# Transformer layer with gated attention branches and a mixture of experts

A Trainium2 kernel in Tile, and a series of changes to it. Each change is traced through the code, then its result is given.

The kernel runs gated attention branches into `x1`, routes the tokens, and then works through 32 experts as 16 pairs in `pair_step`, with a `For_i` loop after pair `MIDP` for experts that have more than 64 tokens. Each pair gathers its tokens with selection matmuls, runs `up`, `hidden`, `turn` and `down`, and its result is added back into `x1` by `combine` during the next pair's step, or in `last_sums` for the last pair. Apart from a few early pieces, expert weights stream through four rings of SBUF tiles, and `bank3` divides the eight PSUM banks among the tags `gu`, `dn`, `xgp`, `ht` and `cb`. The PE order of the pair steps is fixed by `manual_schedule`; on the other engines ready work may be reordered, and the framework inserts every semaphore. A tile takes its slot at its first write and gives it back after its last access, so slot counts decide what may be live together.

## The inputs

The reference program's inputs, by name, type and shape:

~~~text
x: float32 [1, 512, 1024]
mem: float32 [1, 256, 1024]
w_in: float32 [1, 1024, 5632]
w_mem_kv: float32 [1, 1024, 512]
rel_bias: float32 [32, 6]
w_br_moba: float32 [1, 384, 1024]
w_br_sb: float32 [1, 384, 1024]
w_br_mem: float32 [1, 256, 1024]
w_out: float32 [1, 1024, 1024]
ln1_g: float32 [1, 1024]
ln1_b: float32 [1, 1024]
w_router_group: float32 [1, 1024, 4]
b_router_group: float32 [1, 4]
w_router_expert: float32 [1, 1024, 32]
b_router_expert: float32 [1, 32]
w_gate: float32 [1, 32, 1024, 512]
w_up: float32 [1, 32, 1024, 512]
w_down: float32 [1, 32, 512, 1024]
ln2_g: float32 [1, 1024]
ln2_b: float32 [1, 1024]
~~~

## The kernel

This version passes the check below. Parts that the changes do not touch are left out, as marked.

~~~python
import math
from contextlib import ExitStack
import numpy as np
import concourse.bass as bass
import concourse.tile as tile
from concourse import mybir
from concourse._compat import with_exitstack
from concourse.masks import make_identity
F32 = mybir.dt.float32
F32R = mybir.dt.float32r
BF16 = mybir.dt.bfloat16
I32 = mybir.dt.int32
U32 = mybir.dt.uint32
AF = mybir.ActivationFunctionType
ALU = mybir.AluOpType
AX = mybir.AxisListType
PSUM = bass.MemoryType.PSUM
DRAM = bass.MemoryType.DRAM
P = 128
S = 512
D = 1024
KT = D // P
TT = S // P
NE = 32
FE = 512
ALPHA = 2.0 ** 0.25
EPS = 1e-5
NEG = -1e30
N_EARLY = 7
WB, LOOK = 2, 1
F_M, F_A, F_B = 3.9, 3.9, 3.9
H = (slice(0, 64), slice(64, 128))
RA, RB, RC, RD = 6, 4, 4, 2
HALF = 2048
MIDP = 8
CW = 184
BIG = 8192.0
SHARED = ((1, 0), (1, 1), (2, 0), (2, 1))
XTB = 2
HTB = 1
FIRST = (2, 1)
OUT = ((0, 0), (0, 1), (1, 0), (1, 1), (2, 0), (3, 0), (2, 1), (3, 1))
ORDER = "G0 G1 T0 G2 L0 T1 G30 L1 R0 G31 A0 T2 L2 T3 R1 L3 R2 A1 R3 A2 A3"
@with_exitstack
def layer(ctx, tc, xT, xn, memT, w_qk, w_v, w_mk, w_mv, w_g, w_o, rb, oh, ln, wr, br,
          we, cst, out):
    nc = tc.nc
    ve, sc, pe, gp = nc.vector, nc.scalar, nc.tensor, nc.gpsimd
    def pool(name, bufs=1, space=None, side=None, waits=None):
        kw = dict(name=name, bufs=bufs)
        if waits is not None:
            kw["reuse_waits"] = waits
        if space is not None:
            kw["space"] = space
        if side is not None:
            kw["side"] = side
        return tc.tile_pool(**kw)
    cpool = ctx.enter_context(pool("const"))
    ident = cpool.tile([P, P], F32, name="ident")
    make_identity(nc, ident)
    sc.preload_act_table_set("natural_log_exp_and_others")
    def after(ins, first):
        tc.add_manual_dep(ins.ins, first.ins.name, mybir.DependencyInfo(mybir.DependencyClass.NoSync, mybir.DependencyReason.DATA),
                          reason="order")
# ... lines 65 to 74 left out
    xh = xp.tile([P, KT, S], F32R, name="xh")
    xl = xp.tile([P, KT, S], F32R, name="xl")
    yh = yp.tile([P, KT, S], F32R, name="yh")
    yl = yp.tile([P, KT, S], F32R, name="yl")
    vm = xp.tile([P, 2, 256], F32, name="vm")
    km = [[xp.tile([P, 256], F32R, name=f"km{i}{j}") for j in range(2)] for i in range(2)]
    identb = cpool.tile([P, P], BF16, name="identb")
    ve.tensor_copy(identb, ident)
    maskb = cpool.tile([P, P], BF16, name="maskb")
    def split(dst_h, dst_l, src, eng=None):
        if eng is ve:
            ve.tensor_copy(dst_h, src)
        else:
            sc.copy(dst_h, src)
        (gp if eng is gp else ve).tensor_tensor(out=dst_l, in0=src, in1=dst_h.bitcast(F32), op=ALU.subtract)
    def bank(tag):
        return ps.tile([P, 512], F32, name=tag, tag=tag, bufs={"pj": 3, "z": 4, "y": 1}[tag])
    def wload(src, cols=1024, keep=None, parts=1):
        raw = wp.tile([P, 1024], F32, name="wraw", tag="wraw", bufs=3)
        if keep is not None:
            h, l = (keep.tile([P, 1024], F32R, name=f"wo{i}", tag=f"wo{i}", bufs=4) for i in "hl")
        else:
            h = wp.tile([P, 1024], F32R, name="wh", tag="wh", bufs=WB)
            l = wp.tile([P, 1024], F32R, name="wl", tag="wl", bufs=WB)
        for i in range(parts):
            r = slice(i * cols // parts, (i + 1) * cols // parts)
            jobs.last = nc.sync.dma_start(raw[:, r], src[:, r])
            split(h[:, r], l[:, r], raw[:, r], None if keep is None else gp)
        return h, l
    def mm3(o, pairs, start=True, stop=True):
        n = len(pairs)
        for i, (lh, ll, rh, rl) in enumerate(pairs):
            pe.matmul(o, lh, rh, start=start and i == 0, stop=False)
            pe.matmul(o, ll, rh, start=False, stop=False)
            pe.matmul(o, lh, rl, start=False, stop=stop and i == n - 1)
    class Jobs:
        def __init__(self):
            self.jobs, self.pos, self.gen, self.loaded = [], 0, None, {}
        def add(self, name, src, body, cols=1024):
            self.jobs.append((name, src, cols, body))
        def load(self, i, parts=1):
            if i < len(self.jobs) and i not in self.loaded:
                self.loaded[i] = wload(self.jobs[i][1], self.jobs[i][2], parts=parts)
# ... lines 118 to 130 left out
        def fill(self, us):
            while us > 0:
                c = self.step()
                if c is None:
                    return
                us -= c
        def finish(self, name):
            last = max(i for i, j in enumerate(self.jobs) if j[0] == name)
            while self.pos <= last:
                self.step()
    jobs = Jobs()
    def proj_T(rhs_h, rhs_l, n, done):
        def body(w):
            o = bank("pj")
            for k in range(0, KT, 2):
                mm3(o[:, :n], [(w[0][:, j * P:(j + 1) * P], w[1][:, j * P:(j + 1) * P], rhs_h[:, j, :], rhs_l[:, j, :])
                               for j in (k, k + 1)], start=k == 0, stop=k == KT - 2)
                yield 6 * max(n, 256) / 512 * 0.216
            done(o)
        return body
    def put_q(res):
        def done(o):
            for a in range(2):
                qh = ap.tile([P, S], F32R, name="qh", tag="qh", bufs=4)
                ql = ap.tile([P, S], F32R, name="ql", tag="ql", bufs=4)
                own, oth = H[a], H[1 - a]
                sc.mul(qh[own], o[own], 0.125)
                ve.scalar_tensor_tensor(out=ql[own], in0=o[own], scalar=0.125, in1=qh[own].bitcast(F32),
                                        op0=ALU.mult, op1=ALU.subtract)
                ve.tensor_copy(qh[oth], qh[own].bitcast(F32))
                ve.tensor_copy(ql[oth], ql[own].bitcast(F32))
                res.append((qh, ql))
        return done
    def put_k(res, n=S, dst=None):
        def done(o):
            for a in range(2):
                kk = ap.tile([P, S], F32R, name="kk", tag="kk", bufs=4) if dst is None else dst[a]
                sc.copy(kk[H[a], :n], o[H[a], :n])
                res.append(kk)
            for a in range(2):
                own, oth = H[a], H[1 - a]
                ve.tensor_tensor(out=res[a][oth, :n], in0=o[own, :n], in1=res[a][own, :n].bitcast(F32), op=ALU.subtract)
        return done
# ... lines 174 to 176 left out
            def body(w):
                for t in (2 * s, 2 * s + 1):
                    if c == 0:
                        acc[t] = bank("pj")
                    mm3(acc[t][:, :384],
                        [(xh[:, 2 * c + j, t * P:(t + 1) * P], xl[:, 2 * c + j, t * P:(t + 1) * P],
                          w[0][:, j * 384:(j + 1) * 384], w[1][:, j * 384:(j + 1) * 384]) for j in range(2)],
                        start=c == 0, stop=c == 3)
                    if c == 3:
                        sc.copy(v[:, t, :], acc[t][:, :384])
                    yield 0.98
# ... lines 188 to 191 left out
    def put_y(i, yps):
        sc.copy(yh[:, i, :], yps)
        ve.tensor_tensor(out=yl[:, i, :], in0=yps, in1=yh[:, i, :].bitcast(F32), op=ALU.subtract)
    last_exp = [None]
    class Soft:
        def __init__(self, q, k, v, vcol, ytile, i, bias):
            self.q, self.k, self.v, self.vcol, self.ytile, self.i, self.bias = q, k, v, vcol, ytile, i, bias
            self.w = 256 if bias is None else (i + 1) * P
        def scores(self):
            i, w = self.i, self.w
            n = max(w, 256)
            self.p = []
            for a in range(2):
# ... lines 205 to 207 left out
                s_ = ap.tile([P, S], F32, name="s_", tag="s_", bufs=4)
                st = ap.tile([P, 4], F32, name="st", tag="st", bufs=6)
# ... lines 210 to 218 left out
        def turn(self):
            w = self.w
            self.pT = []
            for a in range(2):
                tp = bank("z")
                for j in range(w // P):
                    pe.transpose(tp[:, j * P:(j + 1) * P], self.p[a][:, j * P:(j + 1) * P], ident)
                pT = ap.tile([P, 512], F32, name="pT", tag="pT", bufs=6)
                sc.copy(pT[:, :w], tp[:, :w])
                self.pT.append(pT)
        def values(self):
            i, n = self.i, self.w // P
            if i == 0:
                ycur[0] = bank("y")
            for j in range(n):
                for a in range(2):
                    pe.matmul(ycur[0][H[a], i * P:(i + 1) * P], self.v[:, j, self.vcol + a * 64:self.vcol + a * 64 + 64],
                              self.pT[a][:, j * P:(j + 1) * P], start=j == 0, stop=j == n - 1)
            if i == TT - 1:
                put_y(self.ytile, ycur[0])
    ycur = [None]
    pipe = []
    def advance(unit, us):
        pipe.insert(0, unit)
        if unit is not None:
            unit.scores()
        if len(pipe) > 1 and pipe[1] is not None:
            pipe[1].turn()
        if len(pipe) > 2:
            u = pipe.pop()
            if u is not None:
                u.values()
        jobs.fill(us)
    class Stick(Soft):
        def scores(self):
# ... lines 254 to 256 left out
            for a in range(2):
# ... lines 258 to 261 left out
                keep = ap.tile([P, S], F32, name="keep", tag="keep", bufs=3)
                s_ = ap.tile([P, S], F32, name="s_", tag="s_", bufs=4)
# ... lines 264 to 271 left out
    mh = mp.tile([P, KT, 256], F32R, name="mh")
    ml = mp.tile([P, KT, 256], F32R, name="ml")
    accm = {}
    def mem_v(c):
        def body(w):
            for t in range(2):
                if c == 0:
                    accm[t] = bank("pj")
                mm3(accm[t][:, :256], [(mh[:, 4 * c + j, t * P:(t + 1) * P], ml[:, 4 * c + j, t * P:(t + 1) * P],
                                        w[0][:, j * 256:(j + 1) * 256], w[1][:, j * 256:(j + 1) * 256])
                                       for j in range(4)], start=c == 0, stop=c == 1)
                if c == 1:
                    sc.copy(vm[:, t, :], accm[t][:, :256])
                yield 1.3
# ... lines 286 to 293 left out
    for c in range(2):
        raw = mp.tile([P, 1024], F32, name="mraw", tag="mraw", bufs=2)
# ... lines 296 to 304 left out
    for k2 in range(4):
        if k2 == 2:
            jobs.load(4)
        raw = mp.tile([P, 1024], F32, name="xraw", tag="xraw", bufs=4)
        nc.sync.dma_start(raw, xT[:, k2 * 1024:(k2 + 1) * 1024])
        split(xh[:, 2 * k2:2 * k2 + 2, :], xl[:, 2 * k2:2 * k2 + 2, :], raw.rearrange("p (k t) -> p k t", t=S),
              None if k2 % 2 else gp)
    jobs.finish("mem")
    tmpt = mp.tile([P, P], F32, name="tmpt")
# ... lines 314 to 319 left out
    zero = ap.tile([P, S], F32, name="zero")
    ve.memset(zero, 0.0)
    va = ap.tile([P, TT, 384], F32, name="va")
    vb = ap.tile([P, TT, 384], F32, name="vb")
    gts = {}
    def add_gate(n):
        def done(o):
            t = gpool.tile([P, S], F32, name="gt", tag="gt", bufs=N_EARLY)
            after(sc.activation(out=t, in_=o, func=AF.Sigmoid), last_exp[0])
            gts[n] = t
        jobs.add(f"g{n}", w_g[n // 3 * 4 + n % 3], proj_T(xh, xl, S, done))
# ... lines 331 to 343 left out
    def bias():
        ve.memset(rbt[32:33, :], 1.0)
        sc.dma_start(rbt[0:32, :], rb)
        sc.dma_start(oht, oh)
        pb = bank("z")
        pe.matmul(pb[0:6, 0:384], rbt, oht, start=True, stop=True)
        ve.tensor_copy(vrow, pb[0:6, 0:384])
        sc.dma_start(scr, vrow)
        sc.dma_start(bh[:, :, 0:256], bass.AP(scr.tensor, scr.offset, [[1, P], [384, 6], [1, 256]]))
        sc.dma_start(far, scr[:, 382:383].rearrange("h c -> c h").to_broadcast([P, 6]))
        gp.tensor_copy(bh[:, :, 256:512], far.unsqueeze(2).to_broadcast([P, 6, 256]))
    bstk = ExitStack()
    biasp = bstk.enter_context(pool("bias", side="right"))
    bh = biasp.tile([P, 6, S], F32, name="bh")
    dp = bstk.enter_context(pool("dscr", space=DRAM))
    rbt = biasp.tile([33, 6], F32, name="rbt")
    oht = biasp.tile([33, 384], F32, name="oht")
    vrow = biasp.tile([6, 384], F32, name="vrow")
    far = biasp.tile([P, 6], F32, name="far")
    scr = dp.tile([6, 384], F32, name="scr")
# ... lines 364 to 387 left out
    x1 = x1pool.tile([P, TT, D], F32, name="x1")
    ring2 = ctx.enter_context(pool("ring2", bufs=RB, side="right", waits="tile"))
    op = ostk.enter_context(pool("outp", side="right"))
    mpool = ostk.enter_context(pool("merged", side="right"))
# ... lines 392 to 394 left out
    def add_branch(ct):
        def body(w):
            acc = gpool.tile([P, S], F32, name="macc", tag="macc", bufs=1)
            tmp = gpool.tile([P, S], F32, name="mtmp", tag="mtmp", bufs=1)
            for b, ks in enumerate((range(0, 3), range(3, 6), range(6, 8))):
# ... lines 400 to 403 left out
                if b == 0:
                    ve.tensor_tensor(out=acc, in0=o, in1=g, op=ALU.mult)
                else:
                    ve.tensor_tensor(out=tmp, in0=o, in1=g, op=ALU.mult)
                    ve.tensor_tensor(out=acc, in0=acc, in1=tmp, op=ALU.add)
                yield 1.8
            p = mpool if ct < 6 else wo2[0]
            mg[ct] = (p.tile([P, S], F32R, name="mgh", tag="mgh", bufs=2),
                      p.tile([P, S], F32R, name="mgl", tag="mgl", bufs=2))
            split(mg[ct][0], mg[ct][1], acc)
        jobs.add(f"br{ct}", w_g[4 * ct + 3], body)
    def add_out(ct):
        def body(w):
            mh_, ml_ = mg[ct]
            for t in range(TT):
                ts = slice(t * P, (t + 1) * P)
                for c in range(2):
# ... lines 421 to 423 left out
                    if ct == 0:
                        ve.scalar_tensor_tensor(out=x1[:, t, r], in0=x1[:, t, r], scalar=ALPHA, in1=o,
                                                op0=ALU.mult, op1=ALU.add)
                    else:
                        ve.tensor_tensor(out=x1[:, t, r], in0=x1[:, t, r], in1=o, op=ALU.add)
                yield 1.3
# ... lines 430 to 445 left out
    def ring():
        k = nring[0] % (RA + RB + RC + RD)
        nring[0] += 1
        if k < RB:
            return ring2.tile([P, HALF], F32, name="r2", tag="r2")
        if k < RA + RB:
            return ring1.tile([P, HALF], F32, name="r1", tag="r1")
        if k < RA + RB + RC:
            return ring3.tile([P, HALF], F32, name="r3", tag="r3")
        return ring4.tile([P, HALF], F32, name="r4", tag="r4")
    def fetch(e, j, c, t=None):
        t = ring() if t is None else t
        if isinstance(e, int):
            cuts = (0, HALF // 2, HALF) if (e, j, c) == (NE - 1, 2, 1) else (0, HALF)
            for a, b in zip(cuts, cuts[1:]):
                after(nc.sync.dma_start(t[:, a:b], we[e, j, :, c * HALF + a:c * HALF + b]), lastw[0])
        else:
            nc.sync.dma_start(t, we[bass.ds(e, 1), j].rearrange("o p f -> p (o f)")[:, c * HALF:(c + 1) * HALF])
        return t
    pieces = {}
    def weights(e, j, c):
        if (e, j, c) not in pieces:
            ahead(1)
        return pieces.pop((e, j, c))
    def pieces_of(p):
        return [(e, j, c) for j in range(3) for c in range(2) for e in (2 * p, 2 * p + 1)]
# ... lines 472 to 474 left out
    def ahead(n, ts=()):
        for i in range(n):
            e, j, c = todo[taken[0]]
            taken[0] += 1
            pieces[e, j, c] = fetch(e, j, c, ts[i] if i < len(ts) else None)
    lnb = op.tile([P, 2, D], F32, name="lnb")
    wrt = op.tile([P, KT * 40], F32, name="wrt")
    cs2 = op.tile([P, 160], F32, name="cs2")
    brt = op.tile([P, 40], F32, name="brt")
# ... lines 484 to 503 left out
    def bank3(tag):
        return ps.tile([P, 512], F32, name=tag, tag=tag, bufs={"gu": 2, "dn": 2, "xgp": 1, "ht": 1, "cb": 2}[tag])
    half = cpool.tile([P, 1], F32, name="half")
    ve.memset(half, -0.5)
    rw = op.tile([P, TT, 96], F32, name="rw")
    sm = op.tile([P, TT, 8], F32, name="sm")
    def norm(t, sm, gb, sp):
        v, x = sm[:, t, :], x1[:, t, :]
        ve.tensor_scalar(out=v[:, 2:3], in0=v[:, 0:1], scalar1=v[:, 1:2], scalar2=-1.0 / D, op0=ALU.add, op1=ALU.mult)
        sq = sp.tile([P, D], BF16, name="sq", tag="sq", bufs=1)
# ... lines 514 to 524 left out
    wstk.close()
    ring1 = ctx.enter_context(pool("ring1", bufs=RA, waits="tile"))
    xbp = ctx.enter_context(pool("xb", waits="tile"))
    rpool = ctx.enter_context(pool("rout", waits="tile"))
    gpool2 = ctx.enter_context(pool("slots", waits="tile"))
    cs = rpool.tile([P, CW], F32, name="cs")
    nc.sync.dma_start(cs, cst[:, 0:CW])
    nc.sync.dma_start(cs2, cst[:, CW:CW + 160])
    t = xbp.tile([P, 3 * HALF], F32, name="xb", tag="xb")
    ahead(3, [t[:, i * HALF:(i + 1) * HALF] for i in range(3)])
    ahead(RA)
    i128 = cs[:, 0:128]
    i128b = rpool.tile([P, P], BF16, name="i128b")
    ve.tensor_copy(i128b, i128)
    tok1, npair, lim, tile0 = cs[:, 128:132], cs[:, 132:148], cs[:, 148:180], cs[:, 180:184]
    trib = rpool.tile([P, P], BF16, name="trib")
    oneb = rpool.tile([P, P], BF16, name="oneb")
    ve.tensor_copy(trib, cs2[:, 0:128])
    ve.memset(oneb, 1.0)
    e64b = rpool.tile([P, NE], BF16, name="e64b")
    ve.tensor_copy(e64b, cs2[:, 128:160])
    gmx = rpool.tile([P, TT, 16, 3], F32, name="gmx")
    d0 = rpool.tile([P, TT, 2, 16], F32, name="d0")
    ab = rpool.tile([P, TT, NE], BF16, name="ab")
    wk = rpool.tile([P, TT, 2, 2], F32, name="wk")
    oh2 = rpool.tile([P, TT, 2, NE], F32, name="oh2")
    dst = rpool.tile([P, TT, 2], F32, name="dst")
    i32 = i128[:, 0:NE]
    def turn_x(t):
        xts = []
        for c in range(2):
            tp = bank3("gu")
            xt = op.tile([P, 4, P], F32, name="xt", tag="xt", bufs=XTB)
            for j in range(4):
                k = 4 * c + j
                pe.transpose(tp[:, j * P:(j + 1) * P], x1[:, t, k * P:(k + 1) * P], ident)
            sc.copy(xt.rearrange("p k t -> p (k t)"), tp)
            xts.append(xt)
        return xts
    def route(t, xts):
        lp = bank3("cb")[:, 0:40]
        for k in range(KT):
            pe.matmul(lp, xts[k // 4][:, k % 4, :], wrt[:, k * 40:(k + 1) * 40], start=k == 0, stop=k == KT - 1)
        w = rw[:, t, :]
        ix = op.tile([P, 16], U32, name="ix", tag="ix", bufs=2)
# ... lines 570 to 582 left out
    def rank(t):
        w = rw[:, t, :]
        a0, a1 = oh2[:, t, 0, :], oh2[:, t, 1, :]
        cp = bank3("ht")[:, 0:NE]
        pe.matmul(cp, oneb, e64b, start=True, stop=False)
        for j in range(t):
# ... lines 589 to 593 left out
        junk = op.tile([P, NE], F32, name="junk", tag="junk", bufs=1)
# ... lines 595 to 601 left out
    def settle():
        lg, mg, m8 = rw[:, :, 0:4], rw[:, :, 72:80], rw[:, :, 80:88]
        q = op.tile([P, TT, 8], F32, name="rq")
# ... lines 605 to 611 left out
        g2 = op.tile([P, 2 * TT, 2, NE], F32, name="g2", tag="sq", bufs=1)[:, 0:TT]
# ... lines 613 to 619 left out
    class Pair:
        def __init__(self, p):
            self.p, self.y_h, self.y_l = p, [None, None], [None, None]
        def start(self):
            if self.p < 2:
                self.sel = gpool2.tile([P, TT, P], F32, name="sel", tag="sel", bufs=2)
            else:
                self.sel = gpool2.tile([P, 2 * TT, P], BF16, name="sel", tag="sel", bufs=2)[:, 0:TT, :]
            self.xg = gpool2.tile([P, KT, P], F32, name="xg", tag="xg", bufs=2)
        def select(self, t, d=None):
            if d is None:
                d = (d0[:, t, 0, self.p:self.p + 1], d0[:, t, 1, self.p:self.p + 1])
            i = i128 if self.p < 2 else i128b
            ve.tensor_scalar(out=self.sel[:, t, :], in0=i, scalar1=d[0], scalar2=None, op0=ALU.is_equal)
            ve.scalar_tensor_tensor(out=self.sel[:, t, :], in0=i, scalar=d[1], in1=self.sel[:, t, :],
                                    op0=ALU.is_equal, op1=ALU.add)
        def gather(self, c, bank="xgp"):
            o = bank3(bank)
            for j in range(4):
                k = 4 * c + j
                if self.p < 2:
                    srcs = [(x1[:, t, k * P:(k + 1) * P], self.sel[:, t, :]) for t in range(TT)]
                else:
                    srcs = [(xb[0][:, i, t, k * P:(k + 1) * P], self.sel[:, t, :]) for t in range(TT) for i in range(3)]
                for i, (a, b) in enumerate(srcs):
                    pe.matmul(o[:, j * P:(j + 1) * P], a, b, start=i == 0, stop=i == len(srcs) - 1)
            sc.copy(self.xg[:, 4 * c:4 * c + 4, :], o.rearrange("p (k t) -> p k t", t=P))
        def info(self):
            sp = bank3("ht")
            for t in range(TT):
                if self.p < 2:
                    pe.matmul(sp[:, 0:3], self.sel[:, t, :], gmx[:, t, self.p, :], start=t == 0, stop=t == TT - 1)
                else:
                    for i in range(3):
                        pe.matmul(sp[:, 0:3], self.sel[:, t, :], gmb[0][:, i, t, self.p, :], start=t + i == 0,
                                  stop=t + i == TT + 1)
            si = ep.tile([P, 8], F32, name="si", tag="si", bufs=3)
            ve.tensor_copy(si[:, 0:3], sp[:, 0:3])
            ve.tensor_copy(si[H[1], 0:1], sp[H[1], 1:2])
            self.si = si
        def places(self, n=P):
            self.sT = late[0].tile([P, S], F32R, name="sT", tag="sT", bufs=1)
            spot = self.si[0:n, 4:8]
            ve.tensor_tensor(out=spot, in0=self.si[0:n, 2:3].to_broadcast([n, TT]), in1=tile0[0:n], op=ALU.subtract)
            ve.tensor_tensor(out=self.sT[0:n].rearrange("p (t i) -> p t i", i=P), op=ALU.is_equal,
                             in0=spot.unsqueeze(2).to_broadcast([n, TT, P]),
                             in1=i128[0:n].unsqueeze(1).to_broadcast([n, TT, P]))
        def room(self, c, dt=F32R):
            if dt is F32R:
                self.y_h[c] = late[0].tile([P, 512], F32R, name=f"y_h{c}", tag=f"y_h{c}", bufs=1)
            self.y_l[c] = late[0].tile([P, 512], dt, name=f"y_l{c}", tag=f"y_l{c}", bufs=1)
        def finish(self, c, o):
            if self.y_h[c] is None:
                sc.copy(self.y_l[c], o)
            else:
                split(self.y_h[c], self.y_l[c], o)
        def combine(self, ts, cs=(0, 1), sums=None, banks=("cb", "cb"), n=P):
            for t in ts:
                for c in cs:
                    o = bank3(banks[c])
                    r = slice(c * 512, (c + 1) * 512)
                    sT = self.sT[0:n, t * P:(t + 1) * P]
                    if self.y_h[c] is None:
                        pe.matmul(o, sT.bitcast(F32), self.y_l[c][0:n], start=True, stop=True)
                    else:
                        pe.matmul(o, sT, self.y_h[c][0:n], start=True, stop=False)
                        pe.matmul(o, sT, self.y_l[c][0:n], start=False, stop=True)
                    if sums is None:
                        ve.tensor_tensor(out=x1[:, t, r], in0=x1[:, t, r], in1=o, op=ALU.add)
                    else:
                        ve.scalar_tensor_tensor(out=x1[:, t, r], in0=x1[:, t, r], scalar=1.0, in1=o, op0=ALU.mult,
                                                op1=ALU.add, accum_out=sums[:, t, c:c + 1])
    xb = [None]
    def split3(c):
        r = slice(c * 512, (c + 1) * 512)
        for t in range(TT):
            d = late[0].tile([P, 512], F32, name="r3", tag=("sT", "sq")[t % 2], bufs=1)
            b = [xb[0][:, i, t, r] for i in range(3)]
            sc.copy(b[0], x1[:, t, r])
            ve.tensor_tensor(out=d, in0=x1[:, t, r], in1=b[0], op=ALU.subtract)
            sc.copy(b[1], d)
            ve.tensor_tensor(out=b[2], in0=d, in1=b[1], op=ALU.subtract)
    def split_gates():
        gmb[0] = g = late[0].tile([P, 3, TT, 16, 3], BF16, name="gmb")
        f = lambda a: a.rearrange("p t a c -> p (t a c)")
        r = late[0].tile([P, TT * 48], F32, name="gr", tag="sq", bufs=1)
        ve.tensor_copy(f(g[:, 0]), f(gmx))
        ve.tensor_tensor(out=r, in0=f(gmx), in1=f(g[:, 0]), op=ALU.subtract)
        ve.tensor_copy(f(g[:, 1]), r)
        ve.tensor_tensor(out=f(g[:, 2]), in0=r, in1=f(g[:, 1]), op=ALU.subtract)
    late, gmb = [None], [None]
    pairs = [Pair(p) for p in range(16)]
    pairs[0].start()
    first = []
    def project(t, cols=(0, 1)):
        ts = slice(t * P, (t + 1) * P)
        os_ = [bank3("dn") for c in cols]
        for ks in (range(3), range(3, 4)):
            for c, o in zip(cols, os_):
# ... lines 719 to 727 left out
    def gather0(t):
        for k in range(KT):
            pe.matmul(first[k // 4][:, k % 4 * P:k % 4 * P + P], x1[:, t, k * P:(k + 1) * P], pairs[0].sel[:, t, :],
                      start=t == 0 and k % 4 == 0, stop=t == TT - 1, skip_group_check=True)
    def place(t):
        rank(t)
        pairs[0].select(t, (dst[:, t, 0:1], dst[:, t, 1:2]))
    with tc.manual_schedule(engines={mybir.EngineType.PE}):
        xt_ = {}
        for step in ORDER.split():
            t = int(step[1])
            if step[0] == "G":
                project(t, (0, 1) if len(step) == 2 else (int(step[2]),))
                if t == 0:
                    first += [bank3("xgp"), bank3("cb")]
            elif step[0] == "T":
                xt_[t] = turn_x(t)
            elif step[0] == "L":
                route(t, xt_[t])
            elif step[0] == "R":
                place(t)
            else:
                gather0(t)
        settle()
    for c in range(2):
        sc.copy(pairs[0].xg[:, 4 * c:4 * c + 4, :], first[c].rearrange("p (k t) -> p k t", t=P))
    over = []
    def overflow_table():
        ov = late[0].tile([P, 8, NE], F32, name="ov", tag="ov", bufs=1)
        ove = late[0].tile([1, 20], F32, name="ove")
        ovi = late[0].tile([1, 20], I32, name="ovi")
        dv = late[0].tile([P, TT, 2], F32, name="dv")
        over.extend((ovi, dv))
        ovt = late[0].tile([1, 16, NE], F32, name="ovt", tag="sT", bufs=1)
        cp = bank3("ht")[:, 0:NE]
        for t in range(TT):
            pe.matmul(cp, oneb, ab[:, t, :], start=t == 0, stop=t == TT - 1)
        cnt, nb, inc, exc = (ov[:, i, :] for i in range(4))
        ve.tensor_copy(cnt, cp)
        ve.tensor_scalar(out=nb, in0=cnt, scalar1=64.5, scalar2=None, op0=ALU.is_gt)
        for j in range(2, 8):
            ve.scalar_tensor_tensor(out=nb, in0=cnt, scalar=64.0 * j + 0.5, in1=nb, op0=ALU.is_gt, op1=ALU.add)
        ve.memset(ov[:, 4, :], 1.0)
        ve.tensor_tensor_scan(out=inc, data0=ov[:, 4, :], data1=nb, initial=0.0, op0=ALU.mult, op1=ALU.add)
        ve.tensor_tensor(out=exc, in0=inc, in1=nb, op=ALU.subtract)
        ve.tensor_tensor(out=ovt, in0=ov[0:1, 2:3, :].to_broadcast([1, 16, NE]),
                         in1=i128[0:1, 0:16].unsqueeze(2).to_broadcast([1, 16, NE]), op=ALU.is_le)
        ve.tensor_reduce(out=ove[:, 0:16], in_=ovt, axis=AX.X, op=ALU.add)
        ve.tensor_scalar(out=ove[:, 0:16], in0=ove[:, 0:16], scalar1=float(NE - 1), scalar2=None, op0=ALU.min)
        ve.tensor_copy(ove[:, 16:17], ov[0:1, 2, NE - 1:NE])
        ve.tensor_copy(ovi[:, 0:17], ove[:, 0:17])
        hi, low, base, rf = ov[:, 5, 0:8], ov[:, 5, 8:16], ov[:, 5, 16:24], ov[:, 5, 24:32]
        for t in range(TT):
            for j in range(2):
                ve.scalar_tensor_tensor(out=ov[:, 6, :], in0=oh2[:, t, j, :], scalar=1.0, in1=lim,
                                        op0=ALU.mult, op1=ALU.mult, accum_out=ov[:, 5, 16 + 2 * t + j:17 + 2 * t + j])
        ve.tensor_tensor(out=rf, in0=dst.rearrange("p a b -> p (a b)"), in1=base, op=ALU.subtract)
        ve.tensor_scalar(out=hi, in0=rf, scalar1=0.5 * BIG, scalar2=-BIG, op0=ALU.is_gt, op1=ALU.mult)
        ve.scalar_tensor_tensor(out=rf, in0=rf, scalar=63.5, in1=hi, op0=ALU.add, op1=ALU.add)
        ve.tensor_scalar(out=hi, in0=rf, scalar1=63.5, scalar2=None, op0=ALU.is_gt)
        for j in range(2, 8):
            ve.scalar_tensor_tensor(out=hi, in0=rf, scalar=64.0 * j - 0.5, in1=hi, op0=ALU.is_gt, op1=ALU.add)
        for t in range(TT):
            for j in range(2):
                ve.scalar_tensor_tensor(out=ov[:, 6, :], in0=oh2[:, t, j, :], scalar=1.0, in1=exc,
                                        op0=ALU.mult, op1=ALU.mult, accum_out=ov[:, 5, 16 + 2 * t + j:17 + 2 * t + j])
        ve.tensor_scalar(out=low, in0=base, scalar1=64.0, scalar2=-64.0, op0=ALU.mult, op1=ALU.add)
        ve.tensor_tensor(out=low, in0=low, in1=rf, op=ALU.add)
        ve.tensor_scalar(out=hi, in0=hi, scalar1=0.5, scalar2=-8192.0, op0=ALU.is_lt, op1=ALU.mult)
        ve.tensor_tensor(out=dv.rearrange("p a b -> p (a b)"), in0=low, in1=hi, op=ALU.add)
    ostk.close()
    ring3 = ctx.enter_context(pool("ring3", bufs=RC, waits="tile"))
    ep = ctx.enter_context(pool("ep", side="right", waits="tile"))
    ring4 = ctx.enter_context(pool("ring4", bufs=RD, side="right", waits="tile"))
    once = ExitStack()
    oncep = once.enter_context(pool("once", side="right", waits="tile"))
    t = oncep.tile([P, 2 * HALF], F32, name="once")
    ahead(2, [t[:, 0:HALF], t[:, HALF:]])
    ahead(RC + RD)
    after(sc.preload_act_table(AF.Silu), last_act[0])
    def fold(dst, src):
        a, b = H
        lo = ep.tile([P, 512], F32, name="lo", tag="lo", bufs=1)
        sc.copy(lo[a], src[b])
        dst = lo if dst is None else dst
        ve.tensor_tensor(out=dst[a], in0=src[a], in1=lo[a], op=ALU.add)
        return dst
    def colmm(o, n, lhs, rhs):
        for k in range(n):
            pe.matmul(o[H[k % 2]], lhs(k), rhs(k), start=k < 2, stop=k >= n - 2)
    def row(tag, dt=F32):
        return ep.tile([64, 512], dt, name=tag, tag=tag, bufs=1)
    def up(p, j):
        o = bank3("gu")
        for k in range(KT):
            for q in range(2):
                if k % 4 == 0:
                    w = held[q] = weights(2 * p + q, j, k // 4)
                pe.matmul(o[H[q]], pairs[p].xg[:, k, H[q]], held[q][:, k % 4 * 512:k % 4 * 512 + 512],
                          start=k == 0, stop=k == KT - 1)
        return o
    def hidden(p, g, u):
        gs = ep.tile([P, 512], F32, name="g", tag="g", bufs=1)
        hs = ep.tile([P, 512], F32, name="u", tag="u", bufs=1)
        sc.activation(out=gs, in_=g, func=AF.Silu)
        ve.scalar_tensor_tensor(out=hs, in0=u, scalar=pairs[p].si[:, 0:1], in1=gs, op0=ALU.mult, op1=ALU.mult)
        return hs
    def turn(u, n=P):
        hp = bank3("ht")
        for k in range(4):
            pe.transpose(hp[:, k * n:(k + 1) * n], u[:, k * P:(k + 1) * P], ident[0:n, 0:n])
        hT = late[0].tile([P, 4, P], F32, name="hT", tag="hT", bufs=1)
        sc.copy(hT[:, :, 0:n], hp[:, 0:4 * n].rearrange("p (k t) -> p k t", t=n))
        return hT
    def down(p, hT, c):
        pair = pairs[p]
        pair.room(c, F32 if p == 15 and c == 1 else F32R)
        o = bank3("dn")
        w = [weights(2 * p + q, 2, c) for q in range(2)]
        for k in range(4):
            for q in range(2):
                pe.matmul(o[H[q]], hT[:, k, H[q]], w[q][:, k * 512:(k + 1) * 512], start=k == 0, stop=k == 3)
        pair.finish(c, o)
    sm2 = rpool.tile([P, TT, 8], F32, name="sm2")
    held, lnb2 = [None, None], []
    def pair_step(p):
        g = up(p, 0)
        if p > 0:
            pairs[p - 1].combine((0,))
            pairs[p - 1].combine((1,), banks=("xgp", "ht"))
        u = up(p, 1)
        hs = hidden(p, g, u)
        if p == 0:
            once.close()
            late[0] = ctx.enter_context(pool("late", side="right", waits="tile"))
            split_gates()
        else:
            pairs[p - 1].combine((2,))
            pairs[p - 1].combine((3,), banks=("xgp", "ht"))
        if p < 15:
            pairs[p + 1].gather(0)
        hT = turn(hs)
        if p < 15:
            pairs[p + 1].gather(1, "cb" if p == 0 else "xgp")
            pairs[p + 1].info()
        for c in range(2):
            down(p, hT, c)
        if p == 0:
            xb[0] = xbp.tile([P, 3, TT, D], BF16, name="xb", tag="xb")
            split3(0)
            split3(1)
            for t in range(TT):
                sc.mul(x1[:, t, :], x1[:, t, :], ALPHA)
        if p == 1:
            overflow_table()
        if p != MIDP:
            pairs[p].places()
        if p == 15:
            lnt = ring().rearrange("p (a b) -> p a b", b=D)
            lnb2.append(lnt)
            for i in range(2):
                nc.sync.dma_start(lnt[:, i, :], ln[2 + i:3 + i, :].to_broadcast([P, D]))
    def last_sums(c):
        for t in range(TT):
            v, r = sm2[:, t, :], slice(c * 512, (c + 1) * 512)
            pairs[15].combine((t,), (c,), sm2, (("cb", "cb", "xgp", "ht")[t], ("gu", "gu", "cb", "cb")[t]))
            sq = late[0].tile([P, 512], BF16, name="sq2", tag="sq", bufs=1)
            sc.activation(out=sq, in_=x1[:, t, r], func=AF.Square, bias=v[:, 0:1], scale=-0.5 * D,
                          accum_out=v[:, 3 + c:4 + c])
    def last_norm(gb):
        def inner(t, halves=(0, 1)):
            for i in halves:
                h = slice(i * 512, (i + 1) * 512)
                ve.scalar_tensor_tensor(out=x1[:, t, h], in0=x1[:, t, h], scalar=sm2[:, t, 5:6], in1=gb[:, 0, h],
                                        op0=ALU.add, op1=ALU.mult)
        def outer(t, halves=(0, 1)):
            for i in halves:
                h = slice(i * 512, (i + 1) * 512)
                x, rs = x1[:, t, h], sm2[:, t, 7:8]
                if (t, i) in SHARED:
                    sc.mul(x, x, rs)
                    gp.tensor_tensor(out=x, in0=x, in1=gb[:, 1, h], op=ALU.add)
                else:
                    ve.scalar_tensor_tensor(out=x, in0=x, scalar=rs, in1=gb[:, 1, h], op0=ALU.mult, op1=ALU.add)
        def variance():
            v = [sm2[:, :, i] for i in range(8)]
            ve.scalar_tensor_tensor(out=v[3], in0=v[3], scalar=EPS * D ** 3 / 4.0, in1=v[4], op0=ALU.add, op1=ALU.add)
            ve.scalar_tensor_tensor(out=v[3], in0=v[3], scalar=4.0 / D ** 3, in1=v[6], op0=ALU.mult, op1=ALU.subtract)
            gp.tensor_tensor(out=v[7], in0=v[3], in1=half.to_broadcast([P, TT]), op=ALU.pow)
# ... lines 917 to 936 left out
    def choose(p):
        pairs[p].start()
        for t in range(TT):
            pairs[p].select(t)
    def steps(ps):
        for p in ps:
            if p + 1 < 16:
                choose(p + 1)
            pair_step(p)
    with tc.manual_schedule(engines={mybir.EngineType.PE}):
        pairs[0].info()
        steps(range(MIDP + 1))
    ahead(RA + RB + RC + RD - 2)
    ovi, dv = over
    nov = nc.values_load(ovi[0:1, 16:17], min_val=0, max_val=16)
    with tc.For_i(0, nov, 1) as i:
        e = nc.sync.value_load(ovi[0:1, bass.ds(i, 1)], min_val=0, max_val=NE - 1)
        pair = Pair(0)
        sel = gpool2.tile([P, 2, TT, 64], F32, name="sel_o", tag="sel", bufs=2)
        selb = gpool2.tile([P, 4 * TT, 64], BF16, name="selb_o", tag="sel", bufs=2)[:, 0:TT, :]
# ... lines 957 to 961 left out
        ve.tensor_scalar(out=dv, in0=dv, scalar1=-64.0, scalar2=None, op0=ALU.add)
        sp = bank3("ht")
        for t in range(TT):
            for j in range(2):
                pe.matmul(sp[0:64, 0:2], sel[:, j, t, :], wk[:, t, j, :], start=t + j == 0, stop=t + j == TT)
        pair.si = ep.tile([P, 8], F32, name="si", tag="si", bufs=3)
        ve.tensor_copy(pair.si[0:64, 0:1], sp[0:64, 0:1])
        ve.tensor_copy(pair.si[0:64, 2:3], sp[0:64, 1:2])
        pair.xg = gpool2.tile([P, KT, P], F32, name="xg", tag="xg", bufs=2)
        o = bank3("xgp")
        for k in range(KT):
            for t in range(TT):
                for j in range(3):
                    pe.matmul(o[:, k * 64:(k + 1) * 64], xb[0][:, j, t, k * P:(k + 1) * P], selb[:, t, :],
                              start=t + j == 0, stop=t + j == TT + 1)
        sc.copy(pair.xg[:, :, 0:64], o.rearrange("p (k t) -> p k t", t=64))
        room = [ring(), ring()]
        def up1(j, t):
            w = [fetch(e, j, c, room[c]) for c in range(2)]
            o = bank3("gu")
            colmm(o, KT, lambda k: pair.xg[:, k, 0:64], lambda k: w[k // 4][:, k % 4 * 512:k % 4 * 512 + 512])
            return fold(t, o)
        g = up1(0, row("g"))
        u = up1(1, late[0].tile([64, 512], F32, name="uo", tag="sq", bufs=1))
        sc.activation(out=g, in_=g, func=AF.Silu)
        ve.scalar_tensor_tensor(out=u, in0=u, scalar=pair.si[0:64, 0:1], in1=g, op0=ALU.mult, op1=ALU.mult)
        hT = turn(u, 64)
        pair.places(64)
        for c in range(2):
            w = fetch(e, 2, c, room[c])
            o = bank3("dn")
            colmm(o, 4, lambda k: hT[:, k, 0:64], lambda k: w[:, k * 512:(k + 1) * 512])
            y = fold(None, o)
            pair.y_h[c] = ep.tile([P, 512], F32R, name="y_ho", tag="g", bufs=1)
            pair.y_l[c] = late[0].tile([P, 512], F32R, name="y_lo", tag="sq", bufs=1)
            split(pair.y_h[c][0:64], pair.y_l[c][0:64], y[0:64])
            pair.combine(range(TT), (c,), n=64)
    with tc.manual_schedule(engines={mybir.EngineType.PE}):
        pairs[MIDP].places()
        steps(range(MIDP + 1, 16))
    with tc.manual_schedule(engines={mybir.EngineType.PE, mybir.EngineType.DVE, mybir.EngineType.Activation, mybir.EngineType.Pool,
                                     mybir.EngineType.SP}):
        last_sums(0)
        last_sums(1)
        last_norm(lnb2[0])
_ORDER = ["xT", "xn", "memT", "w_qk", "w_v", "w_mk", "w_mv", "w_g", "w_o", "rb", "oh", "ln", "wr", "br", "we", "cst"]
def layout(inputs):
    f=np.float32
    g=lambda n: np.asarray(inputs[n])
    x=g("x")[0]; mem=g("mem")[0]; w=g("w_in")[0]; wk=g("w_mem_kv")[0]
    def kp(a):
        return a.reshape(8,128,-1).transpose(1,0,2)
    c=np.ascontiguousarray
    qk=[]
    for p in range(3): qk+= [w[:,128*p:128*p+128], w[:,384+128*p:384+128*p+128]]
    for p in range(3): qk+= [w[:,1152+128*p:1152+128*p+128], w[:,1536+128*p:1536+128*p+128]]
    for p in range(2): qk+= [w[:,2304+128*p:2304+128*p+128]]
    d={}
    d["xT"]=c(kp(x.T.copy()).reshape(128,4096))
    d["xn"]=c(x)
    d["memT"]=c(kp(mem.T.copy()).reshape(128,2048))
    d["w_qk"]=c(np.stack([kp(a).reshape(128,1024) for a in qk]))
    wv=[]
    for o in (768,1920):
# ... lines 1026 to 1039 left out
    for m in range(383):
        rel=255-m
        if rel<0: oh[32,m]=-1e30; continue
        b=rel if rel<16 else min(31,16+int(np.log(rel/16.0)/np.log(8.0)*16))
        oh[b,m]=1
    d["oh"]=c(oh[:,382::-1][:,:383]) if 0 else c(np.concatenate([oh[:,382::-1],oh[:,383:]],1))
    d["ln"]=c(np.stack([g("ln1_g")[0],g("ln1_b")[0],g("ln2_g")[0],g("ln2_b")[0]]))
    wrr=np.concatenate([g("w_router_group")[0],np.zeros((1024,4),f),g("w_router_expert")[0]],1)
# ... lines 1048 to 1067 left out
def kernel(**inputs):
# ... lines 1069 to 1075 left out
    for name in _ORDER:
        a = laid[name]
        arrays[f"in_{name}_dram"] = a
        args.append(nc.dram_tensor(f"in_{name}_dram", a.shape, _mybir.dt.from_np(a.dtype), kind="ExternalInput").ap())
    args.append(nc.dram_tensor("out_0_dram", (S, D), F32, kind="ExternalOutput").ap())
# ... lines 1081 to 1085 left out
~~~

## The check

Each version is built for the chip and then run in the instruction-level simulator with its race detector on. The run must end, and the outputs must be finite and agree with the reference within bounds. A version can fail by a data race (a PSUM bank conflict among them), a semaphore race, a deadlock, NaN or inf, wrong values, a read of memory that it has not written, or a refusal by the build. The simulator fills memory that was never written with NaN and refuses most reads of bytes that still belong to an earlier tile. Tile gives a tile its slot at its first write; tiles of one tag take their slots in the order in which the code first writes them, while other ready work may be reordered; a deadlock over slots is found when the kernel is built.

## Change 1, to the kernel above

~~~diff
--- before.py
+++ after.py
@@ -645,7 +645,7 @@
                     pe.matmul(o[:, j * P:(j + 1) * P], a, b, start=i == 0, stop=i == len(srcs) - 1)
             sc.copy(self.xg[:, 4 * c:4 * c + 4, :], o.rearrange("p (k t) -> p k t", t=P))
         def info(self):
-            sp = bank3("ht")
+            sp = bank3("ht" if self.p == 0 else "xgp")
             for t in range(TT):
                 if self.p < 2:
                     pe.matmul(sp[:, 0:3], self.sel[:, t, :], gmx[:, t, self.p, :], start=t == 0, stop=t == TT - 1)
@@ -854,7 +854,7 @@
         g = up(p, 0)
         if p > 0:
             pairs[p - 1].combine((0,))
-            pairs[p - 1].combine((1,), banks=("xgp", "ht"))
+            pairs[p - 1].combine((1,), banks=("dn", "dn"))
         u = up(p, 1)
         hs = hidden(p, g, u)
         if p == 0:
@@ -863,12 +863,12 @@
             split_gates()
         else:
             pairs[p - 1].combine((2,))
-            pairs[p - 1].combine((3,), banks=("xgp", "ht"))
+            pairs[p - 1].combine((3,), banks=("dn", "dn"))
         if p < 15:
             pairs[p + 1].gather(0)
         hT = turn(hs)
         if p < 15:
-            pairs[p + 1].gather(1, "cb" if p == 0 else "xgp")
+            pairs[p + 1].gather(1, "cb")
             pairs[p + 1].info()
         for c in range(2):
             down(p, hT, c)
~~~

This change moves `info` for pairs after the first to bank `xgp`, the second `gather` of pairs 2 to 15 to `cb`, and the `combine` of token tiles 1 and 3 in `pair_step` to `dn`. Two things are to be checked: whether every `dn` tile is read out before `combine` or `down` needs its slot in the fixed PE order, and whether `gather(0)`'s `xgp` tile is copied out before `info` writes that bank.

`bank3` gives `dn` 2 buffers. In `pair_step(p)` the PE writes `dn` in `combine((1,))`, `combine((3,))` and the two `down` calls, two tiles at each point. The step before left two `dn` tiles, which `finish` reads through `split` to make `y_h[c]` and `y_l[c]`. `pairs[p - 1].combine((0,))` stands earlier on the PE, and its four matmuls read `y_h` and `y_l` of both halves, so both tiles are read out before `combine((1,))` writes. A combine tile's one reader is the DVE add into `x1[:, t, r]`, which needs no later matmul. Both slots therefore pass on to `combine((3,))` and then to `down`.

`xgp` has 1 buffer. `gather(0)` fills it, and its `sc.copy` into `self.xg` empties it; `xg` has 2 slots, and `pairs[p - 1].xg` was last read in `up(p - 1, 1)`. `info` follows `turn` and `gather(1, "cb")` on the PE and writes once that copy has released the bank. Its own tile is emptied by the two copies into `si`. For `p > 0`, `gather(1, "cb")` itself takes a `cb` slot after an add of `combine((2,))`. No wait points forward.

Verdict: it passes the check.

Result: the version passed the check.

## Change 2, to the kernel above

~~~diff
--- before.py
+++ after.py
@@ -870,6 +870,7 @@
         if p < 15:
             pairs[p + 1].gather(1, "cb" if p == 0 else "xgp")
             pairs[p + 1].info()
+        pairs[p].places()
         for c in range(2):
             down(p, hT, c)
         if p == 0:
@@ -997,7 +998,6 @@
             split(pair.y_h[c][0:64], pair.y_l[c][0:64], y[0:64])
             pair.combine(range(TT), (c,), n=64)
     with tc.manual_schedule(engines={mybir.EngineType.PE}):
-        pairs[MIDP].places()
         steps(range(MIDP + 1, 16))
     with tc.manual_schedule(engines={mybir.EngineType.PE, mybir.EngineType.DVE, mybir.EngineType.Activation, mybir.EngineType.Pool,
                                      mybir.EngineType.SP}):
~~~

This change adds a `places()` call before `down` in every `pair_step`, keeps the later conditional call, and removes the `pairs[MIDP].places()` after the overflow loop. Two things are to be checked: whether the single `sT` slot is free for the loop's `pair.places(64)` while `pairs[MIDP].sT` awaits its `combine`, and whether at `p == 0` the early `sT` is released before `split3` takes that tag.

`late` gives tag `sT` one slot. For `p == MIDP`, which is 8, the new `places()` writes `pairs[8].sT`, and `if p != MIDP:` skips the later call, so this tile stays bound. Its readers are the matmuls of `pairs[8].combine`, 4 token tiles of 2 halves each, all issued in `pair_step(9)` behind the `For_i` block. Inside that block `pair.places(64)` writes another tile of tag `sT`: two live tiles for one slot.

The circle has two steps. The loop block waits for the slot of `pairs[8].sT`. That slot is released after the last of the `combine` matmuls, which stand in `steps(range(MIDP + 1, 16))` after the loop; the later ones need banks that are emptied by adds into `x1[:, t, r]`, and these must follow the loop's own adds into the same `x1`.

At `p == 0` the early `sT` has one access, its own write. The second `places()` makes a new tile and rebinds `self.sT`, so nothing reads the early one, and `split3` takes the slot. That place holds, but at the loop neither side can move.

Verdict: it deadlocks.

Result: the version deadlocked.

~~~text
DeadlockException: Deadlock detected!
Tile sT_6711 (needed by I-6526, BassTileLoopBlock from kernel.py::953) is waiting for a slot of tag 'sT' (without tag= or offset=, a tile's tag is its name) of pool 'late' (bufs=1); all of that tag's slots are held by sT_6446.
Tile r3_7060 (needed by I-7061, InstDMACopy from kernel.py::461) is waiting for a slot of tag 'r3' (without tag= or offset=, a tile's tag is its name) of pool 'ring3' (bufs=4); all of that tag's slots are held by r3_6490, r3_6492, r3_6494, r3_6496.
Tile r4_7232 (needed by I-7233, InstDMACopy from kernel.py::461) is waiting for a slot of tag 'r4' (without tag= or offset=, a tile's tag is its name) of pool 'ring4' (bufs=2); all of that tag's slots are held by r4_6498, r4_6500.
[cut]
~~~

## Change 3, to the kernel above

~~~diff
--- before.py
+++ after.py
@@ -880,8 +880,7 @@
                 sc.mul(x1[:, t, :], x1[:, t, :], ALPHA)
         if p == 1:
             overflow_table()
-        if p != MIDP:
-            pairs[p].places()
+        pairs[p].places()
         if p == 15:
             lnt = ring().rearrange("p (a b) -> p a b", b=D)
             lnb2.append(lnt)
~~~

This change makes `pair_step` call `places()` for every pair, `MIDP` included, while the call after the overflow loop stays. Two things are to be checked: whether the `sT` written for `MIDP` before the loop is released before the loop's `pair.places(64)` needs the slot, and whether `pairs[MIDP].si` still holds its values when the call after the loop reads it.

`places` makes a new tile at each call: `self.sT = late[0].tile([P, S], F32R, name="sT", tag="sT", bufs=1)`. For `MIDP`, 8, the call in `pair_step` writes one such tile, after the four combines of pair 7 in the same step have read theirs. After the loop `pairs[MIDP].places()` rebinds `self.sT` before any `pairs[8].combine` is issued. The tile written before the loop thus has one write and no reader, and its slot is free once that write ends. The loop's tile then takes it, is read by the loop's `combine`, and gives it up to the call after the loop: three tiles in turn, one slot.

Tag `si` has 3 buffers. `pairs[8].si` is written in `pair_step(7)`, `pairs[9].si` in `pair_step(8)`, and the loop writes a third; pair 7's last use was its own `places()`. The next `si` is that of pair 10, in `pair_step(9)`, after the call in question. `places` reads column 2 and writes only columns 4 to 7, so the second call finds the same inputs and computes the same matrix.

Verdict: it passes the check.

Result: the version passed the check.

## Change 4, on top of change 3

~~~diff
--- before.py
+++ after.py
@@ -870,6 +870,7 @@
         if p < 15:
             pairs[p + 1].gather(1, "cb" if p == 0 else "xgp")
             pairs[p + 1].info()
+        pairs[p].places()
         for c in range(2):
             down(p, hT, c)
         if p == 0:
@@ -880,7 +881,6 @@
                 sc.mul(x1[:, t, :], x1[:, t, :], ALPHA)
         if p == 1:
             overflow_table()
-        pairs[p].places()
         if p == 15:
             lnt = ring().rearrange("p (a b) -> p a b", b=D)
             lnb2.append(lnt)
@@ -996,7 +996,6 @@
             split(pair.y_h[c][0:64], pair.y_l[c][0:64], y[0:64])
             pair.combine(range(TT), (c,), n=64)
     with tc.manual_schedule(engines={mybir.EngineType.PE}):
-        pairs[MIDP].places()
         steps(range(MIDP + 1, 16))
     with tc.manual_schedule(engines={mybir.EngineType.PE, mybir.EngineType.DVE, mybir.EngineType.Activation, mybir.EngineType.Pool,
                                      mybir.EngineType.SP}):
~~~

This change moves `places()` in `pair_step` ahead of `down` and removes the `pairs[MIDP].places()` after the overflow loop. Two things are to be checked: whether the single `sT` slot is free when `split3` and `overflow_table` take that tag in the first two pairs, and whether it is free for the loop's `pair.places(64)` while pair `MIDP` still has its `combine` to come.

At `p == 0`, `places()` now writes `pairs[0].sT` into the one slot of tag `sT`. Its readers are the `combine` matmuls of `pair_step(1)`, the last being `combine((3,))`. `split3(0)` stands between, and for `t` = 0 its tile `d` uses `tag=("sT", "sq")[t % 2]`, so `d` must wait for that slot.

On the PE, `combine((0,))` fills both `cb` buffers and `combine((2,))` needs one of them again before `combine((3,))` can run. Those two tiles are emptied by the adds into `x1[:, 0, r]`. The adds must follow `sc.mul(x1[:, t, :], x1[:, t, :], ALPHA)`, which must follow `split3`'s read `ve.tensor_tensor(out=d, in0=x1[:, t, r], in1=b[0], op=ALU.subtract)`. So `d` waits for `sT`, `sT` for the combines, the combines for `cb`, and `cb` for `d`. `overflow_table`, a pair later, is not reached.

The loop is a second fault: `pairs[8].sT`, read only in `pair_step(9)`, would hold the slot `pair.places(64)` needs. Pair 0 stops eight pairs earlier.

Verdict: it deadlocks.

Result: the version deadlocked.

~~~text
DeadlockException: Deadlock detected!
Tile sel_4923 (needed by I-4925, InstTensorScalarPtr from kernel.py::633) is waiting for a slot of tag 'sel' (without tag= or offset=, a tile's tag is its name) of pool 'slots' (bufs=2); all of that tag's slots are held by sel_4373, sel_4667.
Tile r3_4329 (needed by I-4331, InstTensorTensor from kernel.py::699) is waiting for a slot of tag 'sT' of pool 'late' (bufs=1); all of that tag's slots are held by sT_4299.
Tile cb_4437 (needed by I-4438, InstMatmult from kernel.py::685) is waiting for a slot of tag 'cb' (without tag= or offset=, a tile's tag is its name) of pool 'ps2' (bufs=2); all of that tag's slots are held by cb_4400, cb_4404.
[cut]
~~~

## Change 5, to the kernel above

~~~diff
--- before.py
+++ after.py
@@ -807,7 +807,7 @@
     after(sc.preload_act_table(AF.Silu), last_act[0])
     def fold(dst, src):
         a, b = H
-        lo = ep.tile([P, 512], F32, name="lo", tag="lo", bufs=1)
+        lo = ep.tile([P, 512], F32, name="lo", tag="u", bufs=1)
         sc.copy(lo[a], src[b])
         dst = lo if dst is None else dst
         ve.tensor_tensor(out=dst[a], in0=src[a], in1=lo[a], op=ALU.add)
@@ -854,7 +854,7 @@
         g = up(p, 0)
         if p > 0:
             pairs[p - 1].combine((0,))
-            pairs[p - 1].combine((1,), banks=("xgp", "ht"))
+            pairs[p - 1].combine((1,), banks=("dn", "dn"))
         u = up(p, 1)
         hs = hidden(p, g, u)
         if p == 0:
~~~

This change puts `fold`'s `lo` tile under tag `u`, shared with `hs` of `hidden`, and moves the `combine` of token tile 1 to the `dn` banks. Two things are to be checked: whether no `hs` or earlier `lo` is still to be read when a tile of tag `u` is first written, and whether both `dn` tiles of the previous `down` are read out before that `combine` writes.

The printed calls of `fold` stand inside `For_i`: two through `up1`, then one per half of the down product, four `lo` tiles a trip. Tag `u` has `bufs=1`, and `hs` has the same shape, `[P, 512]` F32. `hs` of pair 8 is read by the four transposes of `turn(hs)` before the loop; `hs` of pair 9 is written after it. An `up1` `lo` is written by `sc.copy(lo[a], src[b])` and read by the add that follows. A `lo` returned as `y` is read by `split`, in its copy and its subtract. None of these readers needs a later `lo`, so the four tiles pass through the slot in turn.

`dn` has 2 buffers, and `down(p - 1)` filled both. `finish` reads each through `split` into `y_h[c]` and `y_l[c]`. `combine((0,))` comes before `combine((1,))` on the PE and reads all four of those tiles, so both banks are empty when `combine((1,))` writes. Its two tiles are released by the adds into `x1[:, 1, r]`, ahead of `down(p)`.

Verdict: it passes the check.

Result: the version passed the check.
